# A change to a kernel

A Trainium2 kernel in raw Bass. Each change is traced through the code before it is run; then its result is given, and at the end why.

## The inputs

From the reference program:

~~~python
D_MODEL = 1024
BATCH = 1
SEQ = 1024
DEPTH = 1
MIX_WIDTH = D_MODEL
ATTN_WIDTH = MIX_WIDTH // 2
POOL_WIDTH = MIX_WIDTH - ATTN_WIDTH
N_DIFF_HEADS = 4
DIFF_HEAD_DIM = ATTN_WIDTH // N_DIFF_HEADS // 2
DIFF_V_DIM = 2 * DIFF_HEAD_DIM
POOL_WINDOWS = (2, 4, 8, 16)
N_POOL_GROUPS = len(POOL_WINDOWS)
POOL_GROUP_DIM = POOL_WIDTH // N_POOL_GROUPS
IN_WIDTH = 3 * ATTN_WIDTH + POOL_WIDTH
FF_MULTIPLE = 256
D_FF = ((8 * D_MODEL + 3 * FF_MULTIPLE - 1) // (3 * FF_MULTIPLE)) * FF_MULTIPLE
Q_BLOCK = 128
NORM_EPS = 1e-5
kernel_name = "hymba_diffattn_multiscale_pool_block"
_drawn_inputs = setup_inputs
def setup_inputs(seed: int = 0) -> dict:
    key = jax.random.key(seed)
    ks = jax.random.split(key, 14)
    f32 = jnp.float32
    def nrm(k, shape, fan_in):
        return jax.random.normal(k, shape, f32) * (fan_in ** -0.5)
    def gain(k, shape):
        return 1.0 + 0.02 * jax.random.normal(k, shape, f32)
    return {
        "x": jax.random.normal(ks[0], (BATCH, SEQ, D_MODEL), f32),
        "norm1_g": gain(ks[1], (DEPTH, D_MODEL)),
        "w_in": nrm(ks[2], (DEPTH, D_MODEL, IN_WIDTH), D_MODEL),
        "lam_qk": 0.1 * jax.random.normal(ks[3], (DEPTH, 4, DIFF_HEAD_DIM), f32),
        "subln_g": gain(ks[4], (DEPTH, DIFF_V_DIM)),
        "pool_w": nrm(ks[5], (DEPTH, N_POOL_GROUPS, POOL_GROUP_DIM, POOL_GROUP_DIM), POOL_GROUP_DIM),
        "pool_scale": gain(ks[6], (DEPTH, POOL_WIDTH)),
        "w_out": nrm(ks[7], (DEPTH, MIX_WIDTH, D_MODEL), MIX_WIDTH),
        "norm2_g": gain(ks[8], (DEPTH, D_MODEL)),
        "w_gate": nrm(ks[9], (DEPTH, D_MODEL, D_FF), D_MODEL),
        "w_up": nrm(ks[10], (DEPTH, D_MODEL, D_FF), D_MODEL),
        "w_down": nrm(ks[11], (DEPTH, D_FF, D_MODEL), D_FF),
        "final_g": gain(ks[12], (D_MODEL,)),
    }
def setup_inputs(seed=0):
    import zlib
    import numpy as np
    out = dict(_drawn_inputs(seed))
    spreads = {}
    factors = {'lam_qk': 8.0, 'subln_g': 5.884, 'pool_scale': 5.288, 'norm2_g': 5.004, 'final_g': 2.894}
    for name, (base, spread) in spreads.items():
        noise = np.random.default_rng([zlib.crc32(name.encode()), seed]).standard_normal(out[name].shape)
        drawn = base * np.exp(spread * noise) if base else spread * noise
        out[name] = __import__('jax').numpy.asarray(drawn.astype(out[name].dtype))
    for name, factor in factors.items():
        out[name] = (out[name] * factor).astype(out[name].dtype)
    return out
~~~

## The kernel

This version passes the check below. Parts that the changes do not touch are left out, as marked.

~~~python
import math
from contextlib import ExitStack
import concourse.bass as bass
from concourse import mybir
F32 = mybir.dt.float32
F32R = mybir.dt.float32r
ALU = mybir.AluOpType
ACT = mybir.ActivationFunctionType
ENG = mybir.EngineType
P = 128
BANK = 512
POOL_WINDOWS = (2, 4, 8, 16)
# ... lines 13 to 17 left out
KIB = 1024
def hybrid_block(nc, x, norm1_g, w_in, lam_qk, subln_g, pool_w, pool_scale, w_out,
                 norm2_g, w_gate, w_up, w_down, final_g, out):
    _, SEQ, D = x.shape
    HD = lam_qk.shape[2]
    VD = subln_g.shape[1]
    POOL = pool_scale.shape[1]
    G = POOL // P
    ATTN = D - POOL
    H = ATTN // VD
    FF = w_gate.shape[2]
    NT = SEQ // P
    KD = D // P
    NF = FF // P
    STEPS = NF // 2
    HALF = SEQ // 2
# ... lines 34 to 36 left out
    with ExitStack() as ctx:
        def sem(name):
            return ctx.enter_context(nc.semaphore(name))
# ... lines 40 to 42 left out
        R3 = R2 + 64 * KIB
        RC = R3 + 48 * KIB
        def at(name, offset, shape, dt=F32):
            return nc.alloc_sbuf_tensor_at(name, [P, *shape], dt, offset=offset)
        hT_hi = at("hT_hi", R0, [KD, SEQ], F32R)
        hT_lo = at("hT_lo", R0 + 32 * KIB, [KD, SEQ], F32R)
        wout_hi = at("wout_hi", R0, [KD, D], F32R)
        wout_lo = at("wout_lo", R0 + 32 * KIB, [KD, D], F32R)
# ... lines 51 to 58 left out
        mixT = at("mixT", R1, [KD, SEQ])
# ... lines 60 to 72 left out
        junk = at("junk", R2 + 24 * KIB, [D])
        xn = at("xn", R2 + 28 * KIB, [2, D])
# ... lines 75 to 79 left out
        pw_lo = at("pw_lo", R2 + 20 * KIB, [G, P], F32R)
        res_hi = at("res_hi", R2 + 44 * KIB, [2, SEQ], F32R)
        res_lo = at("res_lo", R2 + 52 * KIB, [2, SEQ], F32R)
        x2 = at("x2", R2, [NT, D])
        h2T_lo = at("h2T_lo", R2 + 32 * KIB, [KD, SEQ], F32R)
# ... lines 85 to 90 stand in the diff
        g2_row = at("g2_row", RC + 8 * KIB, [D])
        gf_row = at("gf_row", RC + 8 * KIB, [D])
        ident = at("ident", RC + 12 * KIB, [P])
        ones = at("ones", RC + 12 * KIB + 512, [P])
# ... lines 95 to 117 left out
        PS = ctx.enter_context(nc.psum_tensor("PS", [P, 8, BANK], F32))
        def bank(b):
            return PS[:, b, :]
        def blocks(b, n=4):
            return PS[:, b, 0:n * P].rearrange("p (n c) -> p n c", c=P)
        x_in_here = [sem(f"x_in_here{t}") for t in range(NT)]
        x2_here = [sem(f"x2_here{i}") for i in range(NT // 2)]
        small_here, g1_here, g2_here, gf_here = sem("small_here"), sem("g1_here"), sem("g2_here"), sem("gf_here")
        raw_here = [sem(f"raw_here{i}") for i in range(4)]
        pw_here = sem("pw_here")
        dn_here = sem("dn_here")
        ident_set, mhalf_set, ones_set, eps_set, pads_set, mask_set, cnt_set = (
            sem("ident_set"), sem("mhalf_set"), sem("ones_set"), sem("eps_set"), sem("pads_set"),
            sem("mask_set"), sem("cnt_set"))
        dvec = sem("dvec")
        lam_ready, lam_a = sem("lam_ready"), sem("lam_a")
# ... lines 134 to 139 stand in the diff
        res_ready, res_hi_ready, res_lo_ready = sem("res_ready"), sem("res_hi_ready"), sem("res_lo_ready")
        y_mm, y_out = sem("y_mm"), sem("y_out")
        qk_mm, qk_hi, qk_lo = sem("qk_mm"), sem("qk_hi"), sem("qk_lo")
        v_mm, v_raw = sem("v_mm"), sem("v_raw")
        s_mm, s_read, nb_ready, exp_done, att_ready = (
            sem("s_mm"), sem("s_read"), sem("nb_ready"), sem("exp_done"), sem("att_ready"))
        t_mm, t_hi, t_lo = sem("t_mm"), sem("t_hi"), sem("t_lo")
        pv_mm, osq_ready, ss_mm, ln_done, rstd_ready, mix_ready = (
            sem("pv_mm"), sem("osq_ready"), sem("ss_mm"), sem("ln_done"), sem("rstd_ready"), sem("mix_ready"))
        mx_hi, mx_lo = sem("mx_hi"), sem("mx_lo")
        wo_hi, wo_lo = sem("wo_hi"), sem("wo_lo")
        o_mm, x2_add, sq2, pow2, xn2_ready = sem("o_mm"), sem("x2_add"), sem("sq2"), sem("pow2"), sem("xn2_ready")
        tr2, tr2_hi, tr2_lo = sem("tr2"), sem("tr2_hi"), sem("tr2_lo")
        fw_hi, fw_lo, fd_hi, fd_lo = sem("fw_hi"), sem("fw_lo"), sem("fd_hi"), sem("fd_lo")
        gu_mm, silu_done, gated_ready, act_hi_ready, act_ready = (
            sem("gu_mm"), sem("silu_done"), sem("gated_ready"), sem("act_hi_ready"), sem("act_ready"))
        d_mm = sem("d_mm")
        d_free = sem("d_free")
        sq3, pow3, y_ready, out_done = sem("sq3"), sem("pow3"), sem("y_ready"), sem("out_done")
# ... lines 159 to 167 left out
        V0, V1 = ("V", 0, 0, 4), ("V", 1, 4, 4)
        def t_of_step(h, s):
# ... lines 170 to 172 left out
            if s == V1_STEP[h]:
                groups = groups + [V1]
            return groups
        V1_STEP = [4] * (H - 1) + [7]
        T_SEQ = [(h, g) for h in range(H) for s in range(NT + 2) for g in t_of_step(h, s)]
# ... lines 178 to 183 left out
        QK_BANK = (7, 0, 3, 7)
        def v_bank(h, half):
            return 1 if half and h + 1 < H else 7
        def y_bank(g, half):
# ... lines 188 to 193 stand in the diff
        @block.sync
        def _(sp):
            xt = x[0].rearrange("(t p) d -> p t d", p=P)
            w_in_v = w_in[0].rearrange("(k p) n -> p k n", p=P)
            w_out_v = w_out[0].rearrange("(k p) n -> p k n", p=P)
            gate_v = w_gate[0].rearrange("(k p) n -> p k n", p=P)
            up_v = w_up[0].rearrange("(k p) n -> p k n", p=P)
            down_v = w_down[0].rearrange("(f p) n -> p f n", p=P)
            slot = [w_raw[:, c, :].rearrange("p (k n) -> p k n", k=KD) for c in range(4)]
            def load_x(t):
# ... lines 204 to 211 stand in the diff
            load_x(3)
            load_in(1, 3 * ATTN + P)
            load_x(4)
            load_x(5)
# ... lines 216 to 219 left out
            sp.dma_start(pw_raw[:, :, :], pool_w[0].rearrange("g c n -> c g n")).then_inc(pw_here, 16)
            sp.dma_start(lam_in[:, :, :], lam_qk[0:1, :, :].to_broadcast([P, 4, HD])).then_inc(small_here, 16)
            sp.dma_start(subln_c[:, 0:1], subln_g.rearrange("a (d b) -> (a d) b", b=1)).then_inc(small_here, 16)
            for g in range(G):
                sp.dma_start(pscale_c[:, g:g + 1], pool_scale[0].rearrange("(g p b) -> g p b", p=P, b=1)[g])\
                  .then_inc(small_here, 16)
            sp.dma_start(g2_row[:, :], norm2_g[0:1, :].to_broadcast([P, D])).then_inc(g2_here, 16)
            for h in range(H):
                for c in range(3):
                    sp.wait_ge(wlo, blk_u(c) if h == 0 else blk_qkv(h - 1, c))
                    load_in(c, c * ATTN + h * P)
            for n, e in enumerate(WO_ORDER):
                if n == 0:
                    sp.wait_ge(wlo, blk_u(3))
                elif n < 4:
                    sp.wait_ge(wlo, blk_qkv(H - 1, wo_slot(n)))
                else:
                    sp.wait_ge(wo_lo, n - 3)
                sp.dma_start(w_raw[:, wo_slot(n), :], w_out_v[:, e, :]).then_inc(raw_here[wo_slot(n)], 16)
            sp.wait_ge(s_mm, H * NT)
            for i in range(NT // 2):
                if i == 2:
                    sp.wait_ge(pv_mm, H * NPAIR)
                    sp.wait_ge(t_mm, len(T_SEQ))
                sp.dma_start(x2[:, 2 * i:2 * i + 2, :], xt[:, 2 * i:2 * i + 2, :]).then_inc(x2_here[i], 16)
            def load_gu(s, c, kind):
                src = (gate_v, up_v)[kind]
                cols = bass.ds(s * 2 * P + c * P, P) if not isinstance(s, int) else slice(s * 2 * P + c * P, s * 2 * P + c * P + P)
                sp.dma_start(slot[2 * c + kind], src[:, :, cols]).then_inc(raw_here[2 * c + kind], 16)
            for c in range(4):
                n = max(m for m in range(KD) if wo_slot(m) == c)
                sp.wait_ge(wo_lo, n + 1)
                load_gu(0, c // 2, c % 2)
            sp.wait_ge(o_mm, 4 * NPAIR)
            sp.dma_start(dn_raw[:, :, :], down_v[:, 0:2, :]).then_inc(dn_here, 16)
            sp.wait_ge(xn2_ready, NT)
            sp.dma_start(gf_row[:, :], final_g.rearrange("(a d) -> a d", a=1).to_broadcast([P, D])).then_inc(gf_here, 16)
            with nc.Fori(1, STEPS, engines=[ENG.SP]) as s:
                for c in range(4):
                    sp.wait_ge(fw_lo, s * 4 + (c - 3))
                    load_gu(s, c // 2, c % 2)
                sp.wait_ge(fd_lo, s)
                sp.dma_start(dn_raw[:, :, :], down_v[:, bass.ds(s * 2, 2), :]).then_inc(dn_here, 16)
            for t in range(NT - 1):
                sp.wait_ge(y_ready, t + 1)
                sp.dma_start(out[0, t * P:(t + 1) * P, :], x2[:, t, :]).then_inc(out_done, 16)
            for half in range(2):
                cols = slice(half * BANK, (half + 1) * BANK)
                sp.wait_ge(y_ready, NT + half)
                sp.dma_start(out[0, (NT - 1) * P:NT * P, cols], x2[:, NT - 1, cols]).then_inc(out_done, 16)
            sp.wait_ge(out_done, 16 * (NT + 1))
        @block.gpsimd
        def _(gp):
# ... lines 273 to 282 left out
            nc.gpsimd.memset(ones[:, :], 1.0).then_inc(ones_set, 1)
# ... lines 284 to 289 left out
            def low(c, n):
                gp.wait_ge(whi, n)
                nc.gpsimd.tensor_tensor(w_lo[:, c, :], w_raw[:, c, :], w_hi[:, c, :].bitcast(F32),
                                        ALU.subtract).then_inc(wlo, 1)
# ... lines 294 to 308 left out
            nc.gpsimd.tensor_tensor(pw_lo[:, :, :], pw_raw[:, :, :], pw_hi[:, :, :].bitcast(F32),
                                    ALU.subtract).then_inc(wlo, 1)
# ... lines 311 to 316 left out
            for n, e in enumerate(WO_ORDER):
                gp.wait_ge(wo_hi, n + 1)
                nc.gpsimd.tensor_tensor(wout_lo[:, e, :], w_raw[:, wo_slot(n), :], wout_hi[:, e, :].bitcast(F32),
                                        ALU.subtract).then_inc(wo_lo, 1)
# ... lines 321 to 324 left out
            def low_gu(s, c):
                gp.wait_ge(fw_hi, s * 4 + c + 1)
                nc.gpsimd.tensor_tensor(w_lo[:, c, :], w_raw[:, c, :], w_hi[:, c, :].bitcast(F32),
                                        ALU.subtract).then_inc(fw_lo, 1)
            def low_dn(s):
                gp.wait_ge(fd_hi, s + 1)
                nc.gpsimd.tensor_tensor(dn_lo[:, :, :], dn_raw[:, :, :], dn_hi[:, :, :].bitcast(F32),
                                        ALU.subtract).then_inc(fd_lo, 1)
# ... lines 333 to 345 left out
            nc.gpsimd.tensor_tensor(w_lo[:, 0:2, :], dn_raw[:, :, :], w_hi[:, 0:2, :].bitcast(F32),
                                    ALU.subtract).then_inc(fd_lo, 1)
# ... lines 348 to 353 left out
        def _(act):
# ... lines 355 to 358 left out
            def hi_x(t):
                for j in range(2):
                    act.wait_ge(tr1, 2 * t + j + 1)
                    nc.scalar.copy(hT_hi[:, 4 * j:4 * j + 4, t * P:(t + 1) * P],
                                   blocks(tr1_bank(t, j))).then_inc(tr1_hi, 1)
# ... lines 364 to 390 left out
            def u_copy(n):
                half, g = divmod(n, G)
                act.wait_ge(u_mm, n + 1)
                nc.scalar.copy(mixT[:, H + g, half * HALF:(half + 1) * HALF], bank(n % 4)).then_inc(u_raw, 1)
# ... lines 395 to 404 left out
            def qk_high(h, n):
                act.wait_ge(qk_mm, 4 * h + n + 1)
                dst = (q_hi, k_hi)[n % 2]
                nc.scalar.copy(dst[:, (n // 2) * HALF:(n // 2 + 1) * HALF], bank(QK_BANK[n])).then_inc(qk_hi, 1)
# ... lines 409 to 426 left out
            def v_copy(h, half):
# ... lines 428 to 432 left out
                nc.scalar.copy(vT[:, half * HALF:(half + 1) * HALF], bank(v_bank(h, half))).then_inc(v_raw, 1)
            def t_high(h, group):
# ... lines 435 to 437 left out
                if kind == "V":
                    if h:
                        act.wait_ge(pv_mm, NPAIR * h)
# ... lines 441 to 446 left out
                nc.scalar.copy(dst, blocks(4 + i % 2, nb)).then_inc(t_hi, 1)
# ... lines 448 to 455 left out
            def o_square(h, j):
# ... lines 457 to 460 left out
                nc.scalar.activation(o_sq[:, :], PS[:, 6, 0:2 * P], ACT.Square).then_inc(osq_ready, 1)
            def o_rsqrt(h, j):
                n = NPAIR * h + j
                act.wait_ge(ss_mm, n + 1)
                if n:
                    act.wait_ge(mix_ready, n)
                nc.scalar.activation(o_rstd[:, :], PS[:, 6, 2 * P:4 * P], ACT.Ln, bias=eps_c[:, 0:1],
                                     scale=1.0 / VD).then_inc(ln_done, 1)
                act.wait_ge(ln_done, n + 1)
                nc.scalar.activation(o_rstd[:, :], o_rstd[:, :], ACT.Exp, scale=-0.5).then_inc(rstd_ready, 1)
            def wout_high(n):
                e, c = WO_ORDER[n], wo_slot(n)
                count = (1 if c == 3 else 1 + H) + 1 + (n >= 4)
                if n == 0:
                    act.wait_ge(v_mm, 2 * H)
                act.wait_ge(raw_here[c], 16 * count)
                nc.scalar.copy(wout_hi[:, e, :], w_raw[:, c, :]).then_inc(wo_hi, 1)
            def mix_high(t):
                if t == 0:
                    act.wait_ge(qk_mm, 4 * H)
                if t == 2:
                    act.wait_ge(v_mm, 2 * H)
                act.wait_ge(mix_ready, NPAIR * (H - 1) + t // 2 + 1)
                if t >= 4:
                    act.wait_ge(o_mm, 4 * (t // 2 - 1))
                nc.scalar.copy(w_hi[:, t % 4, :].rearrange("p (e n) -> p e n", e=KD),
                               mixT[:, :, t * P:(t + 1) * P]).then_inc(mx_hi, 1)
            act.wait_ge(eps_set, 1)
            for h in range(H):
# ... lines 490 to 494 left out
                if h:
                    for g in t_of_step(h - 1, 9):
                        t_high(h - 1, g)
                    o_rsqrt(h - 1, 2)
                else:
# ... lines 500 to 509 stand in the diff
                        if h:
                            o_square(h - 1, 3)
                        else:
                            y_copy(3)
                    if s == 1:
                        qk_high(h, 2)
                        if h:
                            o_rsqrt(h - 1, 3)
                        t_high(h, V0)
                    if s == 2:
                        qk_high(h, 3)
                    if s == (3 if h + 1 < H else 6):
# ... lines 522 to 529 stand in the diff
                            split_hi(0, 3 + h)
                        if s == 3:
                            act.wait_ge(qk_mm, 4 * h + 4)
                            split_hi(1, 3 + h)
                        if s == 4:
                            act.wait_ge(v_mm, 2 * h + 2)
                            split_hi(2, 3 + h)
                        if s == 7:
                            qk_high(h + 1, 0)
                    else:
# ... lines 540 to 556 stand in the diff
            o_rsqrt(h, 2)
            wout_high(5)
            o_square(h, 3)
            wout_high(6)
            o_rsqrt(h, 3)
            wout_high(7)
            mix_high(2)
            mix_high(3)
            def square_x2(t):
                act.wait_ge(x2_add, 2 * t + 2)
                if t >= 2:
                    act.wait_ge(tr2, 2 * (t - 1))
                nc.scalar.activation(xn2[:, t % 2, :], x2[:, t, :], ACT.Square, accum_out=ss2[:, t:t + 1]).then_inc(sq2, 1)
            def hi_x2(t):
                for j in range(2):
# ... lines 572 to 578 stand in the diff
            def dn_high_last():
                act.wait_ge(dn_here, 16 * STEPS)
                act.wait_ge(gu_mm, 8 * (STEPS - 1) + 4)
                nc.scalar.copy(w_hi[:, 0:2, :], dn_raw[:, :, :]).then_inc(fd_hi, 1)
            def dn_high(s):
                act.wait_ge(dn_here, s * 16 + 16)
                nc.scalar.copy(dn_hi[:, :, :], dn_raw[:, :, :]).then_inc(fd_hi, 1)
            FIRST_GU = [1 + H + sum(wo_slot(n) == c for n in range(KD)) + 1 for c in range(3)] \
                + [1 + sum(wo_slot(n) == 3 for n in range(KD)) + 1]
            for p in range(NPAIR):
                square_x2(2 * p)
                square_x2(2 * p + 1)
                if p + 2 < NPAIR:
# ... lines 592 to 596 left out
                if p < NPAIR - 1:
                    hi_x2(2 * p)
                    hi_x2(2 * p + 1)
            def gate_up(s, c, half, slot):
# ... lines 601 to 604 left out
                nc.scalar.activation(silu_g[:, n % 2, :], bank(2 * half), ACT.Silu).then_inc(silu_done, 1)
# ... lines 606 to 626 left out
            act.wait_ge(o_mm, 4 * NPAIR)
# ... lines 628 to 633 left out
            for t in range(NT):
                for half in range(2):
# ... lines 636 to 639 left out
                    nc.scalar.activation(gated[:, n % 2, :], x2[:, t, half * BANK:(half + 1) * BANK], ACT.Square,
                                         accum_out=ss3[:, n:n + 1]).then_inc(sq3, 1)
        @block.vector
        def _(ve):
            chain = [0]
            def link(ins):
                chain[0] += 1
                ins.then_inc(dvec, 1)
                ve.wait_ge(dvec, chain[0])
            def x_norm(t):
                ve.wait_ge(x_in_here[t], 16)
                ve.wait_ge(pow1, t + 1)
                if t >= 2:
                    ve.wait_ge(tr1, 2 * t - 2)
                nc.vector.scalar_tensor_tensor(out=xn[:, t % 2, :], in0=x_in[:, t, :], scalar=rs1[:, t:t + 1],
                                               in1=g1_row[:, :], op0=ALU.mult, op1=ALU.mult).then_inc(xn_ready, 1)
            def lo_x(t):
                for j in range(2):
                    ve.wait_ge(tr1_hi, 2 * t + j + 1)
                    cols = slice(t * P, (t + 1) * P)
# ... lines 660 to 666 stand in the diff
                    x_norm(t)
                lo_x(t - 1)
                if t == 4:
                    x_norm(4)
            lo_x(NT - 1)
            ve.wait_ge(small_here, 16 * (2 + G))
# ... lines 673 to 676 left out
            ve.wait_ge(dvec, chain[0])
            link(nc.vector.tensor_scalar(subln_c[:, 1:2], subln_c[:, 0:1], 1.0 - LAMBDA_INIT, None, ALU.mult))
            nc.vector.memset(fix[:, :], 0.0).then_inc(lam_ready, 1)
            def pooling(g):
                w = POOL_WINDOWS[g]
                u = mixT[:, H + g, :]
                ve.wait_ge(u_raw, G + g + 1)
# ... lines 684 to 692 left out
                nc.vector.scalar_tensor_tensor(out=resid[g % 2][:, w - 1:SEQ], in0=win[a][:, PAD + w - 1:PAD + SEQ],
                                               scalar=1.0 / w, in1=u[:, w - 1:SEQ], op0=ALU.mult,
                                               op1=ALU.subtract).then_inc(res_ready, 1)
                ve.wait_ge(res_ready, g + 1)
            def res_low(g):
                ve.wait_ge(res_hi_ready, g + 1)
                nc.vector.tensor_tensor(res_lo[:, g % 2, :], resid[g % 2][:, :], res_hi[:, g % 2, :].bitcast(F32),
                                        ALU.subtract).then_inc(res_lo_ready, 1)
                ve.wait_ge(res_lo_ready, g + 1)
            def qk_low(h, n):
                ve.wait_ge(qk_hi, 4 * h + n + 1)
                hi, lo = ((q_hi, q_lo), (k_hi, k_lo))[n % 2]
                cols = slice((n // 2) * HALF, (n // 2 + 1) * HALF)
                nc.vector.tensor_tensor(lo[:, cols], bank(QK_BANK[n]), hi[:, cols].bitcast(F32),
                                        ALU.subtract).then_inc(qk_lo, 1)
            def t_low(h, group):
                kind, n, k0, nb = group
                i = t_index(h, group)
                ve.wait_ge(t_hi, i + 1)
                if kind == "V":
                    lo, hi = v_lo[:, k0:k0 + nb, :], v_hi[:, k0:k0 + nb, :]
                else:
                    cols = slice((n % 2) * P, (n % 2 + 1) * P)
                    lo, hi = attT_lo[:, k0:k0 + nb, cols], attT_hi[:, k0:k0 + nb, cols]
                nc.vector.tensor_tensor(lo, blocks(4 + i % 2, nb), hi.bitcast(F32), ALU.subtract).then_inc(t_lo, 1)
            def mask_max(h, s):
                n = NT * h + s
                L = (s + 1) * P
                ve.wait_ge(s_mm, n + 1)
                if n >= 2:
                    ve.wait_ge(t_mm, last_group(h, "T", s - 2) if s >= 2 else last_group(h - 1, "T", NT + s - 2))
                for r in range(2):
                    nc.vector.tensor_tensor_reduce(
                        out=prob[:, s % 2, r, 0:L],
                        in0=PS[:, 2 * r:2 * r + 2, :].rearrange("p b n -> p (b n)")[:, 0:L],
                        in1=mask[:, SEQ - L:SEQ], scale=1.0, scalar=LOWEST, op0=ALU.add, op1=ALU.max,
                        accum_out=smax[:, s % 2, r:r + 1]).then_inc(s_read, 1)
                ve.wait_ge(s_read, 2 * n + 2)
                nc.vector.tensor_scalar(nbias[:, s % 2, :], smax[:, s % 2, :], -SCALE, None, ALU.mult).then_inc(nb_ready, 1)
            def combine(h, s):
                n = NT * h + s
                L = (s + 1) * P
                ve.wait_ge(exp_done, 2 * n + 2)
# ... lines 736 to 740 left out
                                               op0=ALU.mult, op1=ALU.add).then_inc(att_ready, 1)
            def o_norm(h, j):
                n = NPAIR * h + j
                ve.wait_ge(rstd_ready, n + 1)
# ... lines 745 to 750 stand in the diff
            pooling(1)
            res_low(0)
            pooling(2)
            res_low(1)
            pooling(3)
            ve.wait_ge(lam_a, 1)
            link(nc.vector.tensor_scalar(neg_lam[:, 1:2], lam_exp[:, 1:2], -LAMBDA_INIT, None, ALU.add))
            link(nc.vector.tensor_tensor(neg_lam[:, 0:1], neg_lam[:, 1:2], lam_exp[:, 0:1], ALU.subtract))
            ve.wait_ge(mask_set, 1)
            qk_low(0, 0)
            res_low(2)
            for h in range(H):
                if h:
                    combine(h - 1, NT - 1)
                    for g in t_of_step(h - 1, 8):
                        t_low(h - 1, g)
                qk_low(h, 1)
                if h:
                    for g in t_of_step(h - 1, 9):
                        t_low(h - 1, g)
                    o_norm(h - 1, 2)
                else:
                    res_low(3)
                for s in range(NT):
# ... lines 775 to 783 stand in the diff
                            o_norm(h - 1, 3)
# ... lines 785 to 804 stand in the diff
            o_norm(h, 3)
            mix_low(2)
            mix_low(3)
            def x2_norm(t):
                ve.wait_ge(pow2, t + 1)
                nc.vector.scalar_tensor_tensor(out=xn2[:, t % 2, :], in0=x2[:, t, :], scalar=rs2[:, t:t + 1],
                                               in1=g2_row[:, :], op0=ALU.mult, op1=ALU.mult).then_inc(xn2_ready, 1)
            def lo_x2(t):
                for j in range(2):
# ... lines 814 to 820 stand in the diff
            for p in range(NPAIR):
                ve.wait_ge(x2_here[p], 16)
                for i in range(2):
                    for half in range(2):
# ... lines 825 to 831 stand in the diff
                    mix_low(2 * p + 5)
                x2_norm(2 * p)
                x2_norm(2 * p + 1)
                if p < NPAIR - 1:
                    lo_x2(2 * p)
                    lo_x2(2 * p + 1)
            def gate_up(s, c, half, slot):
                n = 2 * c + half
                ve.wait_ge(gu_mm, s * 8 + (2 * n + 2))
                ve.wait_ge(silu_done, s * 4 + (n + 1))
                nc.vector.tensor_tensor(gated[:, n % 2, :], silu_g[:, n % 2, :], bank(2 * half + 1),
                                        ALU.mult).then_inc(gated_ready, 1)
                ve.wait_ge(act_hi_ready, s * 4 + (n + 1))
                cols = slice(half * HALF, (half + 1) * HALF)
                nc.vector.tensor_tensor(act_lo[:, slot, c, cols], gated[:, n % 2, :],
                                        act_hi[:, slot, c, cols].bitcast(F32), ALU.subtract).then_inc(act_ready, 1)
            def add_down(s, t, half):
                n = 2 * t + half
                cols = slice(half * BANK, (half + 1) * BANK)
                ve.wait_ge(d_mm, s * 16 + (n + 1))
                nc.vector.tensor_tensor(x2[:, t, cols], bank(4 + n % 4), x2[:, t, cols], ALU.add).then_inc(d_free, 1)
# ... lines 853 to 873 left out
            def y_norm(t):
                ve.wait_ge(pow3, t + 1)
                nc.vector.scalar_tensor_tensor(out=x2[:, t, :], in0=x2[:, t, :], scalar=rs3[:, t:t + 1],
                                               in1=gf_row[:, :], op0=ALU.mult, op1=ALU.mult).then_inc(y_ready, 1)
            ve.wait_ge(gf_here, 16)
# ... lines 879 to 883 left out
            for half in range(2):
                cols = slice(half * BANK, (half + 1) * BANK)
                ve.wait_ge(pow3, NT)
                nc.vector.scalar_tensor_tensor(out=x2[:, NT - 1, cols], in0=x2[:, NT - 1, cols],
                                               scalar=rs3[:, NT - 1:NT], in1=gf_row[:, cols], op0=ALU.mult,
                                               op1=ALU.mult).then_inc(y_ready, 1)
        @block.tensor
        def _(pe):
            def three(dst, a_hi, a_lo, b_hi, b_lo, start, stop):
                nc.tensor.matmul(dst, a_hi, b_hi, start=start, stop=False)
# ... lines 894 to 900 stand in the diff
                    cols = slice(half * HALF, (half + 1) * HALF)
                    mm = three(bank(b), w_hi[:, c, ws], w_lo[:, c, ws], hT_hi[:, k, cols], hT_lo[:, k, cols],
                               k == 0, k == KD - 1)
                return mm
            def x_tile(t):
                pe.wait_ge(xn_ready, t + 1)
                for j in range(2):
                    if t >= 2:
                        pe.wait_ge(tr1_lo, 2 * t + j - 3)
                    for k in range(4):
                        kk = 4 * j + k
                        tr = nc.tensor.transpose(bank(tr1_bank(t, j))[:, k * P:(k + 1) * P],
                                                 xn[:, t % 2, kk * P:(kk + 1) * P], ident[:, :])
                    tr.then_inc(tr1, 1)
            def u_group(n):
                half, g = divmod(n, G)
                if half == 0:
                    pe.wait_ge(wlo, blk_u(g))
# ... lines 919 to 927 stand in the diff
            u_group(1)
            x_tile(5)
            u_group(2)
            x_tile(6)
# ... lines 932 to 936 left out
            def y_group(g):
# ... lines 938 to 943 left out
                for half in range(2):
                    cols = slice(half * HALF, (half + 1) * HALF)
                    three(bank(y_bank(g, half)), pw_hi[:, g, :], pw_lo[:, g, :], res_hi[:, g % 2, cols],
                          res_lo[:, g % 2, cols], True, True).then_inc(y_mm, 1)
            def qk_part(h, n, k0=0, k1=KD):
                if k0 == 0:
                    if n < 2:
                        pe.wait_ge(wlo, blk_qkv(h, n))
                    if n == 0 and h:
                        pe.wait_ge(qk_lo, 4 * h)
                    if n == 1 and h:
                        pe.wait_ge(s_read, 2 * NT * h - 1)
                    if n == 2 and h:
                        pe.wait_ge(s_read, 2 * NT * h)
                    if n == 3:
                        pe.wait_ge(v_raw, 2 * h + 1)
                mm = project(QK_BANK[n], n % 2, n // 2, k0, k1)
                if k1 == KD:
                    mm.then_inc(qk_mm, 1)
            def v_part(h, half, k0=0, k1=KD):
# ... lines 964 to 970 left out
                mm = project(v_bank(h, half), 2, half, k0, k1)
                if k1 == KD:
                    mm.then_inc(v_mm, 1)
            def scores(h, s):
                n = NT * h + s
                L = (s + 1) * P
                if n:
                    pe.wait_ge(s_read, 2 * n)
                if s == 0:
                    pe.wait_ge(qk_lo, 4 * h + 2)
                if s == 4:
                    pe.wait_ge(qk_lo, 4 * h + 4)
                    if v_bank(h, 1) == 1:
                        pe.wait_ge(v_raw, 2 * h + 2)
                qs = slice(s * P, (s + 1) * P)
                for k0 in range(0, L, BANK):
                    w = min(BANK, L - k0)
                    ks = slice(k0, k0 + w)
                    for a, b, first, last in ((q_hi, k_hi, True, False), (q_hi, k_lo, False, False),
                                              (q_lo, k_hi, False, True)):
                        for r in range(2):
                            rows = slice(r * HD, (r + 1) * HD)
                            mm = nc.tensor.matmul(PS[:, 2 * r + k0 // BANK, 0:w], a[rows, qs], b[rows, ks],
                                                  start=first, stop=last)
                mm.then_inc(s_mm, 1)
            def transposes(h, group):
                kind, n, k0, nb = group
                i = t_index(h, group)
                if i >= 2:
                    pe.wait_ge(t_lo, i - 1)
                elif i == 0:
                    pe.wait_ge(y_out, 2 * G)
                if kind == "V":
                    pe.wait_ge(v_raw, 2 * h + n + 1)
                else:
                    pe.wait_ge(att_ready, NT * h + n + 1)
                for b in range(nb):
                    kb = k0 + b
                    ks = slice(kb * P, (kb + 1) * P)
                    src = vT[:, ks] if kind == "V" else prob[:, n % 2, 0, ks]
                    tr = nc.tensor.transpose(bank(4 + i % 2)[:, b * P:(b + 1) * P], src, ident[:, :])
                tr.then_inc(t_mm, 1)
            def values(h, j):
                n = NPAIR * h + j
                if n:
                    pe.wait_ge(mix_ready, n)
                pe.wait_ge(t_lo, max(last_group(h, "T", 2 * j + 1), last_group(h, "V", 1 if j >= 2 else 0)))
                for kb in range(2 * j + 2):
                    c0 = 0 if kb <= 2 * j else P
                    mm = three(PS[:, 6, c0:2 * P], v_hi[:, kb, :], v_lo[:, kb, :], attT_hi[:, kb, c0:2 * P],
                               attT_lo[:, kb, c0:2 * P], kb == 0, kb == 2 * j + 1)
                mm.then_inc(pv_mm, 1)
            def square_sum(h, j):
                n = NPAIR * h + j
                pe.wait_ge(osq_ready, n + 1)
                nc.tensor.matmul(PS[:, 6, 2 * P:4 * P], ones[:, :], o_sq[:, :], start=True, stop=True).then_inc(ss_mm, 1)
            pe.wait_ge(ones_set, 1)
            qk_part(0, 0)
            y_group(0)
# ... lines 1030 to 1040 stand in the diff
                else:
                    qk_part(h, 1)
                    y_group(2)
                for s in range(NT):
                    scores(h, s)
                    if s >= 2:
                        for g in t_of_step(h, s):
                            if not (g == V1 and s == 7):
                                transposes(h, g)
                    if s == 0:
                        v_part(h, 0)
                        if h:
                            values(h - 1, 3)
                        else:
                            y_group(3)
                    if s == 1:
                        qk_part(h, 2)
# ... lines 1058 to 1060 left out
                    if s == 2:
                        qk_part(h, 3)
                    if h + 1 < H:
                        if s == 3:
                            v_part(h, 1)
                        if s in Q_PARTS:
                            qk_part(h + 1, 0, *Q_PARTS[s])
                    elif s in V_PARTS:
                        v_part(h, 1, *V_PARTS[s])
                    if s in (4, 6):
# ... lines 1071 to 1116 stand in the diff
                    pe.wait_ge(t_lo, len(T_SEQ))
# ... lines 1118 to 1126 stand in the diff
                    pe.wait_ge(gated_ready, s * 4 + (n - 1))
                for kind in kinds:
                    slot = 2 * c + kind
                    if half == 0:
                        pe.wait_ge(fw_lo, s * 4 + (slot + 1))
                    cols = slice(half * HALF, (half + 1) * HALF)
                    for k in range(KD):
                        ws = slice(k * P, (k + 1) * P)
                        mm = three(bank(2 * half + kind), w_hi[:, slot, ws], w_lo[:, slot, ws],
                                   h2T_hi[:, k, cols], h2T_lo[:, k, cols], k == 0, k == KD - 1)
                    mm.then_inc(gu_mm, 1)
# ... lines 1138 to 1141 left out
            def ff_down(s, slot, hi=dn_hi, lo=dn_lo):
                pe.wait_ge(act_ready, s * 4 + 4)
                pe.wait_ge(fd_lo, s + 1)
                for t in range(NT):
                    ts = slice(t * P, (t + 1) * P)
                    for half in range(2):
                        n = 2 * t + half
                        pe.wait_ge(d_free, s * 16 + (n + 1))
                        cols = slice(half * BANK, (half + 1) * BANK)
                        for c in range(2):
                            mm = three(bank(4 + n % 4), act_hi[:, slot, c, ts], act_lo[:, slot, c, ts],
                                       hi[:, c, cols], lo[:, c, cols], c == 0, c == 1)
                        mm.then_inc(d_mm, 1)
            pe.wait_ge(tr2_lo, 4 * (NPAIR - 1))
# ... lines 1156 to 1190 left out
~~~

## The check

Each version is built for the chip and then run in the instruction-level simulator with its race detector on. The run must end, and the outputs must be finite and agree with the reference within bounds. A version can fail by a data race, a semaphore race, a deadlock, NaN or inf, wrong values, a read of memory that it has not written, or a refusal by the build. The simulator fills memory that was never written with NaN and refuses most reads of bytes that still belong to an earlier tile.

## Change 1, to the kernel above

~~~diff
--- before.py
+++ after.py
@@ -85,6 +85,7 @@
         w_raw = at("w_raw", R3, [4, D])
         w_hi = at("w_hi", R3 + 16 * KIB, [4, D], F32R)
         w_lo = at("w_lo", R3 + 32 * KIB, [4, D], F32R)
+        g1_in = at("g1_in", R3 + 44 * KIB, [D])
         g1_row = at("g1_row", RC, [D])
         mask = at("mask", RC + 4 * KIB, [SEQ])
         xn2 = at("xn2", RC, [2, D])
@@ -134,6 +135,7 @@
         sq1, pow1 = sem("sq1"), sem("pow1")
         poolc = sem("poolc")
         xn_ready = sem("xn_ready")
+        g1_mm, g1_set = sem("g1_mm"), sem("g1_set")
         tr1, tr1_hi, tr1_lo = sem("tr1"), sem("tr1_hi"), sem("tr1_lo")
         whi, wlo = sem("whi"), sem("wlo")
         u_mm, u_raw = sem("u_mm"), sem("u_raw")
@@ -188,6 +190,10 @@
             return ((6, 1), (4, 5))[g % 2][half]
         NPAIR = NT // 2
         WO_ORDER = list(range(H, KD)) + list(range(H))
+        def o_bank(t, half):
+            return (2 * (t % 4) + half + 7) % 8
+        def tr2_bank(t, j):
+            return o_bank(t, j) if t < NT - 2 else 4 + 2 * (t % 2) + j
         def wo_slot(n):
             return (n + 3) % 4
         block = ctx.enter_context(nc.Block())
@@ -204,8 +210,8 @@
                 sp.dma_start(x_in[:, t, :], xt[:, t, :]).then_inc(x_in_here[t], 16)
             def load_in(c, col):
                 sp.dma_start(slot[c], w_in_v[:, :, col:col + P]).then_inc(raw_here[c], 16)
+            sp.dma_start(g1_in[0:1, :], norm1_g[0:1, :]).then_inc(g1_here, 16)
             load_x(0)
-            sp.dma_start(g1_row[:, :], norm1_g[0:1, :].to_broadcast([P, D])).then_inc(g1_here, 16)
             load_x(1)
             load_x(2)
             load_in(0, 3 * ATTN)
@@ -500,10 +506,14 @@
                     res_high(3)
                     y_copy(2)
                 for s in range(NT):
+                    if h == H - 1 and s == 6:
+                        wout_high(0)
                     if s >= 2:
                         for g in t_of_step(h, s):
                             if not (g == V1 and s == 7):
                                 t_high(h, g)
+                    if s in (5, 7):
+                        o_rsqrt(h, (s - 5) // 2)
                     exps(h, s)
                     if s == 0:
                         v_copy(h, 0)
@@ -522,8 +532,6 @@
                         v_copy(h, 1)
                     if s in (4, 6):
                         o_square(h, (s - 4) // 2)
-                    if s in (5, 7):
-                        o_rsqrt(h, (s - 5) // 2)
                     if h + 1 < H:
                         if s == 2:
                             act.wait_ge(qk_mm, 4 * h + 3)
@@ -540,17 +548,16 @@
                         if s == 5:
                             mix_high(0)
                         if s == 6:
+                            wout_high(1)
+                        if s == 7:
                             mix_high(1)
-                            wout_high(0)
-                        if s == 7:
+                            wout_high(2)
                             t_high(h, V1)
-                            wout_high(1)
             h = H - 1
             for g in t_of_step(h, 8):
                 t_high(h, g)
-            wout_high(2)
+            wout_high(3)
             o_square(h, 2)
-            wout_high(3)
             for g in t_of_step(h, 9):
                 t_high(h, g)
             wout_high(4)
@@ -572,7 +579,7 @@
                     act.wait_ge(tr2, 2 * t + j + 1)
                     act.wait_ge(mx_lo, t + 1)
                     nc.scalar.copy(h2T_hi[:, 4 * j:4 * j + 4, t * P:(t + 1) * P],
-                                   blocks(4 * ((t // 2) % 2) + 2 * (t % 2) + j)).then_inc(tr2_hi, 1)
+                                   blocks(tr2_bank(t, j))).then_inc(tr2_hi, 1)
             def gu_high(s, c):
                 act.wait_ge(raw_here[c], (s + FIRST_GU[c]) * 16)
                 nc.scalar.copy(w_hi[:, c, :], w_raw[:, c, :]).then_inc(fw_hi, 1)
@@ -660,7 +667,9 @@
                     nc.vector.tensor_tensor(hT_lo[:, 4 * j:4 * j + 4, cols], blocks(tr1_bank(t, j)),
                                             hT_hi[:, 4 * j:4 * j + 4, cols].bitcast(F32),
                                             ALU.subtract).then_inc(tr1_lo, 1)
-            ve.wait_ge(g1_here, 16)
+            ve.wait_ge(g1_mm, 2)
+            nc.vector.tensor_copy(g1_row[:, :], PS[:, 0:2, :].rearrange("p b n -> p (b n)")).then_inc(g1_set, 1)
+            ve.wait_ge(g1_set, 1)
             x_norm(0)
             for t in range(1, NT):
                 if t != 4:
@@ -745,6 +754,12 @@
                 nc.vector.scalar_tensor_tensor(out=mixT[:, h, j * 2 * P:(j + 1) * 2 * P], in0=PS[:, 6, 0:2 * P],
                                                scalar=subln_c[:, 1:2], in1=o_rstd[:, :], op0=ALU.mult,
                                                op1=ALU.mult).then_inc(mix_ready, 1)
+            def mix_low(t):
+                ve.wait_ge(mx_hi, t + 1)
+                nc.vector.tensor_tensor(w_lo[:, t % 4, :].rearrange("p (e n) -> p e n", e=KD),
+                                        mixT[:, :, t * P:(t + 1) * P],
+                                        w_hi[:, t % 4, :].bitcast(F32).rearrange("p (e n) -> p e n", e=KD),
+                                        ALU.subtract).then_inc(mx_lo, 1)
             ve.wait_ge(pads_set, 2)
             ve.wait_ge(cnt_set, PAD)
             pooling(0)
@@ -775,9 +790,12 @@
                     mask_max(h, s)
                     if s:
                         combine(h, s - 1)
+                    if s in (5, 7):
+                        o_norm(h, (s - 5) // 2)
                     if s >= 2:
                         for g in t_of_step(h, s):
-                            t_low(h, g)
+                            if not (g == V1 and s == 7):
+                                t_low(h, g)
                     if s == 1:
                         qk_low(h, 2)
                         if h:
@@ -785,20 +803,14 @@
                         t_low(h, V0)
                     if s == 2:
                         qk_low(h, 3)
-                    if s in (5, 7):
-                        o_norm(h, (s - 5) // 2)
                     if s == NT - 1 and h + 1 < H:
                         qk_low(h + 1, 0)
-            def mix_low(t):
-                ve.wait_ge(mx_hi, t + 1)
-                nc.vector.tensor_tensor(w_lo[:, t % 4, :].rearrange("p (e n) -> p e n", e=KD),
-                                        mixT[:, :, t * P:(t + 1) * P],
-                                        w_hi[:, t % 4, :].bitcast(F32).rearrange("p (e n) -> p e n", e=KD),
-                                        ALU.subtract).then_inc(mx_lo, 1)
+                    if h == H - 1 and s == 6:
+                        mix_low(0)
             h = H - 1
+            mix_low(1)
+            t_low(h, V1)
             combine(h, NT - 1)
-            mix_low(0)
-            mix_low(1)
             for g in t_of_step(h, 8) + t_of_step(h, 9):
                 t_low(h, g)
             o_norm(h, 2)
@@ -814,7 +826,7 @@
                     ve.wait_ge(tr2_hi, 2 * t + j + 1)
                     cols = slice(t * P, (t + 1) * P)
                     nc.vector.tensor_tensor(h2T_lo[:, 4 * j:4 * j + 4, cols],
-                                            blocks(4 * ((t // 2) % 2) + 2 * (t % 2) + j),
+                                            blocks(tr2_bank(t, j)),
                                             h2T_hi[:, 4 * j:4 * j + 4, cols].bitcast(F32),
                                             ALU.subtract).then_inc(tr2_lo if t < NT - 2 else d_free, 1)
             ve.wait_ge(g2_here, 16)
@@ -825,7 +837,7 @@
                         t = 2 * p + i
                         cols = slice(half * BANK, (half + 1) * BANK)
                         ve.wait_ge(o_mm, 2 * t + half + 1)
-                        nc.vector.tensor_tensor(x2[:, t, cols], bank(4 * (p % 2) + 2 * i + half), x2[:, t, cols],
+                        nc.vector.tensor_tensor(x2[:, t, cols], bank(o_bank(t, half)), x2[:, t, cols],
                                                 ALU.add).then_inc(x2_add, 1)
                 if p + 2 < NPAIR:
                     mix_low(2 * p + 4)
@@ -894,7 +906,8 @@
                 nc.tensor.matmul(dst, a_hi, b_lo, start=False, stop=False)
                 return nc.tensor.matmul(dst, a_lo, b_hi, start=False, stop=stop)
             Q_PARTS = {3: (0, 2), 4: (2, 3), 5: (3, 5), 6: (5, 6), 7: (6, 8)}
-            V_PARTS = {4: (0, 3), 5: (3, 6), 6: (6, 8)}
+            V_PARTS = {3: (0, 2), 4: (2, 4), 5: (4, 6), 6: (6, 8)}
+            K_SPLIT = 6
             def project(b, c, half, k0=0, k1=KD):
                 for k in range(k0, k1):
                     ws = slice(k * P, (k + 1) * P)
@@ -919,9 +932,15 @@
                 if n >= 4:
                     pe.wait_ge(u_raw, n - 3)
                 project(n % 4, g, half).then_inc(u_mm, 1)
+            pe.wait_ge(ones_set, 1)
+            pe.wait_ge(g1_here, 16)
+            for half in range(2):
+                nc.tensor.matmul(bank(half), ones[0:1, :], g1_in[0:1, half * BANK:(half + 1) * BANK],
+                                 start=True, stop=True).then_inc(g1_mm, 1)
             pe.wait_ge(ident_set, 1)
             for t in range(4):
                 x_tile(t)
+            pe.wait_ge(g1_set, 1)
             pe.wait_ge(tr1_lo, 8)
             u_group(0)
             x_tile(4)
@@ -1030,11 +1049,11 @@
             y_group(1)
             for h in range(H):
                 if h:
-                    qk_part(h, 1, 0, KD // 2)
+                    qk_part(h, 1, 0, K_SPLIT)
                     for g in t_of_step(h - 1, 8):
                         transposes(h - 1, g)
                     values(h - 1, 2)
-                    qk_part(h, 1, KD // 2, KD)
+                    qk_part(h, 1, K_SPLIT, KD)
                     for g in t_of_step(h - 1, 9):
                         transposes(h - 1, g)
                     square_sum(h - 1, 2)
@@ -1071,46 +1090,57 @@
                         values(h, (s - 4) // 2)
                     if s in (5, 7):
                         square_sum(h, (s - 5) // 2)
-            transposes(H - 1, V1)
-            def out_project(p, n0, n1):
-                for n in range(n0, n1):
-                    e = WO_ORDER[n]
-                    if p == 0:
-                        pe.wait_ge(wo_lo, n + 1)
-                    es = slice(e * P, (e + 1) * P)
-                    for i in range(2):
-                        c = (2 * p + i) % 4
-                        for half in range(2):
-                            cols = slice(half * BANK, (half + 1) * BANK)
-                            mm = three(bank(4 * (p % 2) + 2 * i + half), w_hi[:, c, es], w_lo[:, c, es],
-                                       wout_hi[:, e, cols], wout_lo[:, e, cols], n == 0, n == KD - 1)
-                            if n == KD - 1:
-                                mm.then_inc(o_mm, 1)
+            def out_project(t, n):
+                e = WO_ORDER[n]
+                if t < 2:
+                    pe.wait_ge(wo_lo, n + 1)
+                es = slice(e * P, (e + 1) * P)
+                for half in range(2):
+                    cols = slice(half * BANK, (half + 1) * BANK)
+                    mm = three(bank(o_bank(t, half)), w_hi[:, t % 4, es], w_lo[:, t % 4, es],
+                               wout_hi[:, e, cols], wout_lo[:, e, cols], n == 0, n == KD - 1)
+                    if n == KD - 1:
+                        mm.then_inc(o_mm, 1)
             def x2_tiles(p):
+                if p == NPAIR - 1:
+                    pe.wait_ge(x2_add, 2 * NT)
                 for t in (2 * p, 2 * p + 1):
                     pe.wait_ge(xn2_ready, t + 1)
                     for j in range(2):
-                        b = 4 * (p % 2) + 2 * (t % 2) + j
+                        b = tr2_bank(t, j)
                         for k in range(4):
                             kk = 4 * j + k
                             tr = nc.tensor.transpose(bank(b)[:, k * P:(k + 1) * P], xn2[:, t % 2, kk * P:(kk + 1) * P],
                                                      ident[:, :])
                         tr.then_inc(tr2, 1)
             h = H - 1
+            pe.wait_ge(v_raw, 2 * H)
+            pe.wait_ge(s_read, 2 * NT * H - 1)
+            pe.wait_ge(mx_lo, 1)
+            out_project(0, 0)
+            out_project(0, 1)
+            transposes(h, V1)
             for g in t_of_step(h, 8):
                 transposes(h, g)
-            values(h, 2)
             pe.wait_ge(s_read, 2 * NT * H)
             pe.wait_ge(mx_lo, 2)
-            out_project(0, 0, 2)
+            out_project(1, 0)
+            values(h, 2)
+            out_project(1, 1)
             for g in t_of_step(h, 9):
                 transposes(h, g)
             square_sum(h, 2)
-            out_project(0, 2, 4)
+            for n in (2, 3):
+                out_project(0, n)
+                out_project(1, n)
             values(h, 3)
-            out_project(0, 4, 6)
+            for n in (4, 5):
+                out_project(0, n)
+                out_project(1, n)
             square_sum(h, 3)
-            out_project(0, 6, 8)
+            for n in (6, 7):
+                out_project(0, n)
+                out_project(1, n)
             for p in range(1, NPAIR):
                 pe.wait_ge(mx_lo, 2 * p + 2)
                 if p == 1:
@@ -1118,9 +1148,11 @@
                     pe.wait_ge(mix_ready, H * NPAIR)
                 else:
                     pe.wait_ge(tr2_lo, 4 * (p - 1))
-                out_project(p, 0, 4)
-                x2_tiles(p - 1)
-                out_project(p, 4, 8)
+                for n in range(KD):
+                    if n == KD // 2:
+                        x2_tiles(p - 1)
+                    out_project(2 * p, n)
+                    out_project(2 * p + 1, n)
             def gate_up(s, c, half, kinds=range(2)):
                 n = 2 * c + half
                 if not (isinstance(s, int) and s == 0 and n < 2):
~~~

### Trace

1. The hunks in order.
   - `g1_in` at R3+44 KiB, 4 KiB. New `g1_mm`, `g1_set`.
   - `o_bank`, `tr2_bank`.
   - The g1 DMA becomes one row.
   - ACT: `wout_high`, `o_rsqrt` and `mix_high(1)` move; `hi_x2` uses new banks.
   - Vector: `g1_row` comes from PSUM banks 0-1; `o_norm`, `mix_low` and `t_low(h, V1)` move; `lo_x2` and the x2 adds use new banks.
   - Tensor: two broadcast matmuls, new `V_PARTS`, `K_SPLIT` 6, `out_project` per tile, a wait in `x2_tiles`, a new tail.

2. Broadcast of g1. The DMA writes `g1_in[0:1, :]`, and PE waits `g1_here` 16 and `ones_set` 1. Each matmul takes stationary `[1,128]` and moving `[1,512]`, both fp32, into one bank with `start=True`. Every one of the 128 rows gets 1.0 × g1. Vector waits `g1_mm` 2, copies 1024 fp32 from banks 0-1 to `g1_row`, and waits `g1_set` before `x_norm(0)`. The Trainium skill on VectorE says a same-engine read-after-write needs a semaphore; `g1_set` is that semaphore.

3. Do later PE writes hit banks 0-1 during the copy? `x_tile(0)` waits `xn_ready` 1, which `x_norm(0)` raises after `g1_set`. `u_group(0)` also follows `pe.wait_ge(g1_set, 1)`. Closed for any `tr1_bank`.

4. `g1_in` occupies R3+44..48 KiB, which is `w_lo[:, 3, :]` (R3+32+12). Its later writer is Pool's `low(3, ...)`, gated by `whi` from ACT. ACT's `hi_x` waits `tr1`, which PE raises after the g1 matmuls; matmuls complete in order. If any `hi_x` precedes the slot 3 high copy, the overwrite is ordered. That order is in left-out lines. `u_group(3)` is late on PE, after at least `x_tile(6)`, so nothing printed points against it. The `ones` memset is printed ahead of the `low` helper; the Pool lines before it are left out.

5. `o_rsqrt(h, 0)` before `exps(h, 5)`: can it block PE? It needs `ss_mm` from `square_sum(h, 0)` at PE step 5. Before that PE runs `scores(h, 5)` (needs `mask_max(h, 4)`) and T3 (needs `combine(h, 3)` and an older `t_lo`). `osq_ready` comes from ACT step 4. None needs ACT's step 5 exps. Vector's `o_norm(h, 0)` then comes before `t_low` of T3, whose `t_high` ACT issues before `o_rsqrt`. Step 7 has the same shape: PE's T5a and T5b need `combine(h, 5)` and T4's `t_lo`, both from Vector step 6. No cycle.

6. Last head, ACT step 6 begins with `wout_high(0)`, waiting `v_mm` 2H. PE finishes `v_part(h, 1, 6, 8)` in step 6 after T4a and T4b. In-head indices: V0=0, T0..T3=1..4, T4=5,6, T5=7,8, V1=9, T6=10,11, T7=12,13. T4b needs `t_lo` through T3, made in step 5. So `v_mm` arrives without ACT's step 6 work. It also covers the last readers of hT_hi and hT_lo, which wout overwrites.

7. `V_PARTS` now starts `v_part(h, 1)` at s=3, on bank 7 for the last head. Bank 7 still holds `qk_part(h, 3)` from s=2, read by `qk_low(h, 3)` at the end of Vector step 2. `scores(h, 4)` waits `qk_lo` 4h+4, but now comes later. Does `v_part` itself wait? Its waits are in left-out lines. `scores(h, 3)` and T1 wait only for events earlier than `qk_low(h, 3)`. This stays unproved, with no printed failure. If the wait is there, Vector reaches `qk_low(h, 3)` without PE step 3 and nothing hangs.

8. PE tail. Tile 0 uses `o_bank` 7 and 0; tile 1 uses 1, 2; tile 2 uses 3, 4; tile 3 uses 5, 6. Bank 7 is covered by `v_raw` 2H. Bank 0 is covered by `s_read` 2·NT·H−1, the r=0 read of banks 0-1. Tile 1 waits `s_read` 2·NT·H. The stationary slots need `mx_lo` 1 and 2. `mix_low(0)` is in Vector step 6 on `mx_hi` 1 (ACT step 5); `mix_low(1)` follows ACT's step 7 `mix_high(1)`. Both overwrite Q/K slots after `qk_mm` 4H.

9. Tail waits.
   - `out_project(0, 1)` needs `wo_lo` 2: `wout_high(1)` ends ACT step 6.
   - V1 (i=9) needs `t_lo` through T5a. T6b needs V1: ACT does it in step 7, Vector right after `mix_low(1)`.
   - `values(h, 2)` needs V1, not T6.
   - n=2,3 need `wout_high(2)` and `(3)`, both before `o_square(h, 2)`.
   - n=5 needs `o_rsqrt(h, 2)` passed, and `square_sum(h, 2)` precedes.
   - n=6 follows `values(h, 3)`, which ACT's `o_square(h, 3)` needs.
   - n=7 follows `square_sum(h, 3)`.
   
   Vector reads V1 before T6 and T7, so the `t_lo` count keeps the T_SEQ order.

10. Counts of `o_mm`. At n=7, tile 0 gives 1, 2 and tile 1 gives 3, 4, matching Vector's `2t+half+1`. `mix_high(4)` waits `o_mm` 4, hence after both users of slots 0 and 1.

11. Bank reuse.
   - p=1 writes 3..6 after all `s_read`, `t_lo` at len(T_SEQ) and `mix_ready` H·NPAIR.
   - `x2_tiles(0)` writes 7,0,1,2 after `xn2_ready`, which Vector raises after all four adds.
   - p=2 writes 7,0,1,2 after `tr2_lo` 4.
   - p=3 writes 3..6 after `tr2_lo` 8.
   - `x2_tiles(3)` writes 4..7: banks 4..6 are covered by `x2_add` 16, and bank 7 (tile 4) by `tr2_lo` 12 if the call follows that printed wait. ACT and Vector use the same `tr2_bank`.

12. Gate and up use banks 0..3. Bank 3 now holds tile 6 half 0, read by its x2 add after `tr2_lo` 12. Could gate_up race it? Bank 3 belongs to half 1, whose h2T columns include tiles 6 and 7, so it must follow `x2_tiles(3)` and its `x2_add` 16. Half 0 uses banks 0-1, released by `tr2_lo` 12. The call order is left out, but the data forces it.

13. `K_SPLIT` 6 changes only where the first part ends; no wait hangs on 4. `V_PARTS` covers k 0..8 once, and the wait and increment at k0=0 and k1=8 fire once each.

14. Nothing printed fails. The riskiest new access is bank 7 in `v_part` at s=3, resting on left-out waits; then `g1_in` over `w_lo` slot 3. Among printed accesses, out_project's early bank 0 write is closed by `pe.wait_ge(s_read, 2 * NT * H - 1)`. The forecast is a pass, with a data race the likeliest alternative.

Verdict before the run: it passes the check (chance of passing: 82 in 100).

### Result

The version passed the check.

## Why change 1 passed

A near version failed with a data race:

~~~text
PsumBankConflict: PSUM bank conflict (core 0): Activation READ(PS) and the earlier PE WRITE(PS) both use PSUM bank 5, partitions 0-31, and nothing orders them: the earlier instruction is PE instruction #1535 and engine Activation is only synchronized with PE instructions through #1519.
Prior Instruction I-4505 :  PE Matmult out=[dt.float32@PS_set+2944:[[4096, 128], [1, 128]]] in=[dt.float32@ident_97_set:[[128, 128], [1, 128]], dt.float32@vT_69_set+896:[[1024, 128], [1, 128]]] start_tensor_calc=True stop_tensor_calc=True is_transpose=True tile_size=(128, 128) tile_position=(0, 0)  update:S[t_mm]++1
[cut]
~~~

From that version to this one:

~~~diff
--- before.py
+++ after.py
@@ -1091,5 +1091,4 @@
                     if s in (5, 7):
                         square_sum(h, (s - 5) // 2)
-            transposes(H - 1, V1)
             def out_project(t, n):
                 e = WO_ORDER[n]
~~~

The weak spot is the last head's V1 transpose, moved behind `out_project(0, 0)` and `out_project(0, 1)`. Its readers are released by bare counts, ACT by `t_mm` and Vector by `t_hi`, so each group must be transposed exactly once, in `T_SEQ` order. A head has 14 groups (V0, V1, four for T0 to T3, eight for T4 to T7), so this V1 has index 3·14+9 = 51: bank 4+1 = 5, complete at `t_mm` 52. Deleting `transposes(H - 1, V1)` leaves one V1 call, and the loop skips it by `if not (g == V1 and s == 7)`.

The near version kept both calls. The first brings `t_mm` to 52, so ACT's `t_high(h, V1)` may read bank 5 while the second rewrites it. The message fits: the write reads `vT_69_set+896` (block 7) and goes to offset 2944 = 5·512+384. Two `out_project` calls are 12 matmuls and V1 is 4 transposes, which is exactly 1535−1519; ACT is thus likely ordered only behind the first copy. The wait inside `t_high` is left out.

The deciding rule comes from the message and from the skill page on PSUM: accesses by two engines to one bank and quadrant must be ordered. That page says a collision on the chip is an error and can corrupt data; it makes no exception for copies that write equal values. The near version on a chip was not run.

The trace in hindsight. The forecast was right. Step 9 came nearest: it followed V1 at i=9 and kept the `t_lo` count in `T_SEQ` order. It never tested that V1 is transposed once, nor the `t_mm` count that releases ACT, so the near fault was not excluded in words. Steps 4 and 7 rested on left-out lines (the slot 3 high copy, the waits in `v_part`), and steps 11 and 12 on the left-out call of `x2_tiles(3)`. The pass settles these for the simulator: no race was reported on `g1_in`, on bank 7 or on banks 3 to 7, and no deadlock occurred. It settles nothing about the chip.

To carry over. When a producer call that increments a counting semaphore is moved, check that the old call is gone and that each consumer's wait value names exactly one completed write of its bank, even if a repeat would write the same data.
